# A change to a kernel

A Trainium2 kernel in Tile for eight cores. Each change is traced through the code before it is run; then its result is given, and at the end why.

## The inputs

From the reference program:

~~~python
D_MODEL = 1024
BATCH = 1
SEQ = 512
DEPTH = 2
DEC_BATCH = 1
DEC_SEQ = 512
PAST_LEN = 128
HEAD_DIM = 64
GRID_W = 64
NA_HEADS = 4
NA_WIN_H = 8
NA_WIN_W = 16
SW_HEADS = 4
SW_KV_HEADS = 2
SW_HALF_WINDOW = 128
SW_BLOCK = 128
DIL_PAIRS = ((128, 1), (512, 4), (2048, 16))
DIL_HEADS_PER_GROUP = 2
DIL_HEADS = DIL_HEADS_PER_GROUP * len(DIL_PAIRS)
DIFF_HEADS = 4
DIFF_HALF = HEAD_DIM // 2
DIFF_Q_BLOCK = 128
T5_BUCKETS = 32
T5_MAX_DIST = 128
T5_B0 = 0
T5_C0 = T5_B0 + SW_HEADS
T5_D0 = T5_C0 + DIL_HEADS
T5_HEADS = T5_D0 + DIFF_HEADS
A_W = 3 * NA_HEADS * HEAD_DIM
B_W = (SW_HEADS + 2 * SW_KV_HEADS) * HEAD_DIM
C_W = 3 * DIL_HEADS * HEAD_DIM
D_W = 3 * DIFF_HEADS * HEAD_DIM
PROJ_WIDTH = A_W + B_W + C_W + D_W
SPLIT_POINTS = (A_W, A_W + B_W, A_W + B_W + C_W)
MIX_WIDTH = (NA_HEADS + SW_HEADS + DIL_HEADS + DIFF_HEADS) * HEAD_DIM
D_FF = 2816
RMS_EPS = 1e-6
NEG_INF = -1e30
kernel_name = 'hybrid_parallel_heads_bidir_encoder'
_drawn_inputs = setup_float32
def setup_float32(seed: int = 0) -> dict:
    key = jax.random.key(0)
    ks = jax.random.split(key, 24)
    D = D_MODEL
    def nrm(k, shape, scale):
        return jax.random.normal(k, shape, jnp.float32) * scale
    return {
        'x_prompt': nrm(ks[0], (BATCH, SEQ, D), 1.0),
        'x_sample': nrm(ks[1], (DEC_BATCH, DEC_SEQ, D), 1.0),
        'c_prompt': nrm(ks[2], (BATCH, D), 1.0),
        'c_sample': nrm(ks[3], (DEC_BATCH, D), 1.0),
        'norm_attn_g': 1.0 + nrm(ks[4], (DEPTH, D), 0.05),
        'norm_ffn_g': 1.0 + nrm(ks[5], (DEPTH, D), 0.05),
        'w_ada': nrm(ks[6], (DEPTH, D, 6 * D), 0.5 * D ** -0.5),
        'b_ada': nrm(ks[7], (DEPTH, 6 * D), 0.02),
        'w_in': nrm(ks[8], (DEPTH, D, PROJ_WIDTH), D ** -0.5),
        'qkn_a': 1.0 + nrm(ks[9], (DEPTH, 2, HEAD_DIM), 0.05),
        'qkn_b': 1.0 + nrm(ks[10], (DEPTH, 2, HEAD_DIM), 0.05),
        'qkn_c': 1.0 + nrm(ks[11], (DEPTH, 2, HEAD_DIM), 0.05),
        'qkn_d': 1.0 + nrm(ks[12], (DEPTH, 2, DIFF_HALF), 0.05),
        'rpb_a': nrm(ks[13], (DEPTH, NA_HEADS, 2 * NA_WIN_H - 1, 2 * NA_WIN_W - 1), 0.1),
        'sink_b': nrm(ks[14], (DEPTH, SW_HEADS), 0.5),
        't5_table': nrm(ks[15], (T5_BUCKETS, T5_HEADS), 0.1),
        'lam_d': nrm(ks[16], (DEPTH, 4, DIFF_HALF), 0.1),
        'subln_d': 1.0 + nrm(ks[17], (DEPTH, HEAD_DIM), 0.05),
        'w_out': nrm(ks[18], (DEPTH, MIX_WIDTH, D), MIX_WIDTH ** -0.5),
        'w_up': nrm(ks[19], (DEPTH, D, 2 * D_FF), D ** -0.5),
        'conv_w': nrm(ks[20], (DEPTH, 3, 2 * D_FF), 0.3) + jnp.array([0.0, 1.0, 0.0], jnp.float32)[None, :, None],
        'conv_b': nrm(ks[21], (DEPTH, 2 * D_FF), 0.02),
        'w_down': nrm(ks[22], (DEPTH, D_FF, D), D_FF ** -0.5),
    }
def setup_float32(seed=0):
    import zlib
    import numpy as np
    out = dict(_drawn_inputs(seed))
    spreads = {}
    factors = {'norm_attn_g': 8.0,
     'qkn_a': 8.0,
     'qkn_b': 8.0,
     'qkn_c': 8.0,
     'qkn_d': 8.0,
     'rpb_a': 8.0,
     'sink_b': 8.0,
     't5_table': 8.0,
     'lam_d': 8.0,
     'subln_d': 7.085,
     'conv_b': 6.144}
    for name, (base, spread) in spreads.items():
        noise = np.random.default_rng([zlib.crc32(name.encode()), seed]).standard_normal(out[name].shape)
        drawn = base * np.exp(spread * noise) if base else spread * noise
        out[name] = __import__('jax').numpy.asarray(drawn.astype(out[name].dtype))
    for name, factor in factors.items():
        out[name] = (out[name] * factor).astype(out[name].dtype)
    return out
def setup_inputs():
    return {k: jnp.asarray(v).astype(jnp.bfloat16) for k, v in setup_float32(0).items()}
~~~

## The kernel

This version passes the check below. Parts that the changes do not touch are left out, as marked.

~~~python
import math
import numpy as np
import ml_dtypes
from concourse import bass, mybir
from concourse.libnrt import PhysicalAddress, logical_to_physical_core_id
from concourse.replica_groups import get_dma_mask_from_physical
F32 = mybir.dt.float32
F16 = mybir.dt.float16
I32 = mybir.dt.int32
BF = mybir.dt.bfloat16
ACT = mybir.ActivationFunctionType
ALU = mybir.AluOpType
AX = mybir.AxisListType
NARM = 512
NEG = -1e30
EPS = 1e-6
T5_THRESH = (1, 2, 3, 4, 5, 6, 7, 8, 12, 16, 23, 32, 46, 64, 91)
def input_shard_spec():
    return {}
def t5_bucket(rel):
    n = abs(int(rel))
    b = sum(1 for t in T5_THRESH if n >= t)
    return b + (16 if rel > 0 else 0)
# ... lines 24 to 27 left out
    ps = arm.pa.phys
# ... lines 29 to 38 left out
def consts_np():
# ... lines 40 to 53 left out
    oh = np.zeros((32, 1024), np.float32)
    for i in u:
        oh[t5_bucket(d[i]), i] = 1
# ... lines 57 to 94 left out
    return c
def send(cc, sem, src, slot):
    for arm in cc.tc.SwitchCoreId([mybir.EngineType.Pool], n=NARM):
        j, rt = routes(arm)
        cc.remote_dma_fused([
            bass.RemoteDMATransfer(
                dma_engine_mask=m, srcs=[src(jj)],
                dsts=[bass.Dst(slot(j), rid=pa.rid, pnc=pa.pnc, write_sem=sem.sem)])
            for jj, pa, m in rt])
def collective(tc, outs, sems):
    return tc.collective(replica_groups=[list(range(8))], alternate_barrier_sems=True, shared_outs=outs, sems=sems)
def kernel(tc, ins, outs):
# ... lines 107 to 113 left out
    V, S, G, T = nc.vector, nc.scalar, nc.gpsimd, nc.tensor
    cn = consts_np()
    dr = {k: nc.inline_tensor(np.ascontiguousarray(v), name="k_" + k) for k, v in cn.items()}
    with contextlib.ExitStack() as st:
        sb = st.enter_context(tc.sbuf_pool(name="sb", bufs=1))
        wk = st.enter_context(tc.sbuf_pool(name="wk", bufs=2))
        wk4 = st.enter_context(tc.sbuf_pool(name="wk4", bufs=4))
# ... lines 121 to 125 left out
        def mmt():
            return pmm.tile([128, 512], F32, name="mm")
        def ipt():
            return pip.tile([128, 512], F32, name="ip")
        crow = sb.tile([16, 128], BF, name="crow")
        for s, nm in enumerate(("c_prompt", "c_sample")):
            sy.dma_start(out=crow[8 * s:8 * s + 8, :], in_=ins[nm][0, :].rearrange("(k p) -> k p", p=128))
        ident = sb.tile([128, 128], F32, name="ident")
        S.dma_start(out=ident[:], in_=dr["ident"][:, :])
        grow = sb.tile([32, 128], BF, name="grow")
        S.dma_start(out=grow[0:16, :], in_=ins["norm_attn_g"][:, :].rearrange("l (k p) -> (l k) p", p=128))
        S.dma_start(out=grow[16:32, :], in_=ins["norm_ffn_g"][:, :].rearrange("l (k p) -> (l k) p", p=128))
        bada = sb.tile([1, 2, 768], BF, name="mr")
        wada = [None, None]
        def gated(bi, on):
            if on is not None:
                tc.add_manual_dep(bi.ins, on.ins.name, mybir.DependencyInfo(mybir.DependencyClass.Sync, mybir.DependencyReason.DATA),
                                  reason="the load stays behind the exchange")
        def load_ada(l, on=None):
            wada[l] = sb.tile([128, 8, 768], BF, name="wd")
            for hf in range(2):
                gated(sy.dma_start(out=wada[l][:, 4 * hf:4 * hf + 4, :],
                                   in_=ins["w_ada"][l, 512 * hf:512 * hf + 512, bass.ds(pid * 768, 768)].rearrange("(k p) n -> p k n", p=128)), on)
        xin = sb.tile([128, 2, 1024], BF, name="xn")
        for s, nm in enumerate(("x_prompt", "x_sample")):
            sy.dma_start(out=xin[:, s, :], in_=ins[nm][0, bass.ds(j * 128, 128), :].rearrange("(i c) d -> c i d", c=4))
        flag = sb.tile([128, 2], F32, name="flag")
        sy.dma_start(out=flag[:], in_=dr["flag"][bass.ds(pid, 1), :].broadcast_to([128, 2]))
        hsel = sb.tile([16, 640], BF, name="usAB")
# ... lines 155 to 157 left out
        selc = sb.tile([32, 8], F32, name="selc")
        sy.dma_start(out=selc[:], in_=dr["sel"][bass.ds(pid * 32, 32), :])
        wout = sb.tile([128, 9, 1024], BF, name="wout")
        W = {}
        HEADS = ((j * 64, 256), None, (2432 + j * 64, 256), (1280 + hh * 64, 384), (1408 + hh * 64, 384), (1536 + hh * 64, 384))
        def win_part(l, slots, on=None):
            for (t, h) in slots:
                if h == 1:
                    off = 768 + (j * 64 if t == 0 else 256 + 128 * (t - 1) + kv * 64)
                else:
                    off = HEADS[h][0] + HEADS[h][1] * t
                gated(sy.dma_start(out=W["in"][:, :, 6 * t + h, :],
                                   in_=ins["w_in"][l, :, bass.ds(off, 64)].rearrange("(k p) n -> p k n", p=128)), on)
        def new_win():
            W["in"] = sb.tile([128, 8, 18, 64], BF, name="win")
        def load_wout(l, on=None):
            w = ins["w_out"]
            for h, c0, c1, r in ((0, 0, 3, 0), (1, 0, 3, 256), (0, 1, 4, 896), (1, 1, 4, 512), (0, 2, 5, 640), (1, 2, 5, 768),
                                 (0, 6, 7, 128), (1, 6, 7, 384)):
                gated(sy.dma_start(out=wout[64 * h:64 * h + 64, c0:c1 + 1:c1 - c0, :],
                                   in_=w[l, r:r + 128, :].rearrange("(a p) n -> p a n", p=64)), on)
            gated(sy.dma_start(out=wout[:, 8, :], in_=w[l, 1024:1152, :]), on)
        def load_wup(l, on=None):
            w = ins["w_up"]
            wup = W["up"] = sb.tile([128, 8, 2, 640], BF, name="wup")
            wupm = W["upm"] = sb.tile([128, 8, 2, 64], BF, name="wupm")
            for h in range(2):
                gated(sy.dma_start(out=wup[:, :, h, :],
                                   in_=w[l, :, bass.ds(2816 * h + j * 704, 640)].rearrange("(k p) n -> p k n", p=128)), on)
            for h in range(2):
                gated(sy.dma_start(out=wupm[:, :, h, :],
                                   in_=w[l, :, bass.ds(2816 * h + j * 704 + 640, 64)].rearrange("(k p) n -> p k n", p=128)), on)
        def load_wd(l, on=None):
            w = ins["w_down"]
            wd = W["d"] = sb.tile([128, 6, 1024], BF, name="wd")
            gated(sy.dma_start(out=wd[:, 0:5, :], in_=w[l, bass.ds(704 * j, 640), :].rearrange("(c p) n -> p c n", p=128)), on)
            gated(sy.dma_start(out=wd[0:64, 5, :], in_=w[l, bass.ds(704 * j + 640, 64), :]), on)
        new_win()
        win_part(0, [(0, 2), (0, 3), (1, 2), (1, 3)] + [(2, h) for h in range(6)])
        oh = sb.tile([34, 1024], BF, name="g16")
        tT = sb.tile([16, 34], BF, name="tT")
        G.memset(tT[:], 0.0)
        S.dma_start(out=tT[14:16, :], in_=dr["tt"][:, :])
        S.dma_start(out=tT[0:14, 0:32], in_=ins["t5_table"][:, :].rearrange("b h -> h b"))
        S.dma_start(out=oh[:], in_=dr["oh"][:, :])
        ohc = sb.tile([34, 256], BF, name="ohc")
        S.dma_start(out=ohc[:], in_=dr["ohc"][:, :])
        s0 = sb.tile([128, 3, 3], F16, name="s0")
        b0 = sb.tile([38, 3, 2, 128], F16, name="b0")
        qrow = sb.tile([2, 2, 3, 128], BF, name="usD")
        amask = sb.tile([128, 64], BF, name="amask")
        lamr = sb.tile([128, 2, 4, 32], BF, name="lamr")
        sinkr = sb.tile([128, 2], BF, name="sinkr")
        subr = sb.tile([128, 2, 64], BF, name="subr")
# ... lines 212 to 225 left out
        scra = nc.dram_tensor("scr_a", (2, 128 * 1920), BF)
        biasA = sb.tile([128, 14, 64], BF, name="biasA")
        rpbt = sb.tile([128, 15, 31], BF, name="rr")
        def load_rpb(l):
            sy.dma_start(out=rpbt[:].rearrange("p a b -> p (a b)"),
                         in_=ins["rpb_a"][l, bass.ds(j, 1), :, :].rearrange("o a b -> o (a b)").broadcast_to([128, 465]))
        def build_bias_a(l):
            rr = rpbt
            rp = sb.tile([128, 15, 128], BF, name="rp")
            G.memset(rp[:], 0.0)
            G.tensor_copy(rp[0:64, 0:14, 112:128], rr[0:64, 1:15, 0:16])
            G.tensor_copy(rp[0:64, 1:15, 0:15], rr[0:64, 1:15, 16:31])
            G.tensor_copy(rp[64:128, 0:14, 48:79], rr[64:128, 0:14, :])
            sy.dma_start(out=scra[l, :].rearrange("(p f) -> p f", p=128), in_=rp[:].rearrange("p a b -> p (a b)"))
            for c in range(4):
                o = scra[l, 127 + 1919 * c:128 + 1919 * c]
                sy.dma_start(out=biasA[32 * c:32 * c + 32, :, :],
                             in_=bass.AP(tensor=o.tensor, offset=o.offset, ap=[[4 * 1919, 32], [128, 14], [1, 64]]))
        def mask_bias_a():
            G.tensor_tensor(biasA[:], biasA[:], amask[:].unsqueeze(1).broadcast_to([128, 14, 64]), ALU.add)
        wz = wk4.tile([128, 512], F16, name="P")
        V.memset(wz[:], 0.0)
        def warm(n, src, lhs):
            p = ipt()
            for _ in range(n):
                T.matmul(p[:], lhsT=lhs, rhs=src, start=True, stop=True)
        warm(5, wz[:], wz[:, 0:128])
        ident16 = sb.tile([128, 128], F16, name="ident16")
        V.tensor_copy(ident16[:], ident[:])
        one4 = sb.tile([1, 4], F16, name="one4")
        V.memset(one4[:, 0:2], 1.0)
        V.memset(one4[:, 2:4], 0.0)
        def colform(rows, n):
            r32 = wk.tile([n, 128], F32, name="cf%d" % n)
            V.tensor_copy(r32[:], rows)
            p = mmt()
            T.transpose(p[:, 0:n], r32[:], ident[0:n, 0:n])
            return p
        def rsqrt(y, m, shape, tag, eng=None):
            E = eng or V
            t = wk.tile(shape, F32, name="nt" + tag)
# ... lines 267 to 279 left out
        ct = sb.tile([128, 16], F32, name="ct")
        V.tensor_copy(ct[:], cp[:, 0:16])
        ce = sb.tile([128, 16], F32, name="ce")
# ... lines 283 to 286 left out
        sl = sb.tile([128, 8, 4], F16, name="sl")
# ... lines 288 to 290 left out
        gcol = sb.tile([128, 32], F32, name="gcol")
# ... lines 292 to 294 left out
        x = sb.tile([128, 1024], F32, name="x")
        def build_x():
            for hf in range(2):
                cs = slice(512 * hf, 512 * hf + 512)
                S.activation(x[:, cs], xin[:, 0, cs], ACT.Copy, scale=flag[:, 0:1])
                V.scalar_tensor_tensor(x[:, cs], xin[:, 1, cs], flag[:, 1:2], x[:, cs], ALU.mult, ALU.add)
        mall = [None, None]
        modc = [sb.tile([128, 4, 8], F32, name="modc%d" % l) for l in range(2)]
        gates = [[None, None], [None, None]]
        def ada(l):
            msb = sb.tile([4, 768], F32, name="hs")
# ... lines 306 to 313 left out
            ma = mall[l] = sb.tile([32, 768], F32, name="mall%d" % l)
# ... lines 315 to 318 left out
        def build_mod(l):
# ... lines 320 to 323 left out
            pc = wk.tile([128, 8, 6], F32, name="pc")
            V.tensor_copy(pc[:], p[:, 0:48].rearrange("p (o r) -> p r o", o=6))
            pf = pc[:].rearrange("p r o -> p (r o)")
            for i, m in enumerate((0, 1, 3, 4)):
                if i % 2 == 0:
                    V.tensor_copy(modc[l][:, i, :], pf[:, 8 * m:8 * m + 8])
                else:
                    n = i // 2
                    V.scalar_tensor_tensor(modc[l][:, i, :], pf[:, 8 * m:8 * m + 8], 1.0,
                                           gcol[:, 16 * n + 8 * l:16 * n + 8 * l + 8], ALU.add, ALU.mult)
        def build_gates(l, which=((0, 2), (1, 5))):
            ma = mall[l]
            for n, m in which:
                g = sb.tile([128, 1024], F16, name="gate%d" % n)
                c = 0
                while c < 1024:
                    r, o = divmod(1024 * m + c, 768)
                    w = min(768 - o, 1024 - c, 512)
                    p = mmt()
                    T.matmul(p[:, 0:w], lhsT=selc[:, r:r + 1].broadcast_to([32, 128]), rhs=ma[:, o:o + w], start=True, stop=True)
                    S.copy(g[:, c:c + w], p[:, 0:w])
                    c += w
                gates[l][n] = g
        qcol = sb.tile([128, 3, 2], F32, name="qcol")
        nlam = sb.tile([128, 2], F32, name="nlam")
        subg = sb.tile([128, 2, 64], F32, name="subg")
        sink = sb.tile([128, 2], F32, name="sink")
        nsink = sb.tile([128, 2], F32, name="nsink")
        def small_setup():
            qpr = sb.tile([2, 3, 128], F32, name="usAB")
            V.tensor_tensor(qpr[:], qrow[:, 0], qrow[:, 1], ALU.mult)
            V.tensor_scalar(qpr[:], qpr[:], 0.125, None, ALU.mult)
            V.tensor_scalar(qpr[:, 2, 0:64], qpr[:, 2, 0:64], 8.0 / math.sqrt(32.0), None, ALU.mult)
            p = mmt()
            for t in range(3):
                T.transpose(p[:, 2 * t:2 * t + 2], qpr[:, t, :], ident[0:2, 0:2])
            V.tensor_copy(qcol[:].rearrange("p a b -> p (a b)"), p[:, 0:6])
            lt = sb.tile([128, 2, 2, 32], F32, name="lt")
            lv = lamr[:].rearrange("p l (a b) e -> p l a b e", b=2)
            V.tensor_tensor(lt[:], lv[:, :, :, 0, :], lv[:, :, :, 1, :], ALU.mult)
            ls = sb.tile([128, 2, 2], F32, name="ls")
            V.tensor_reduce(ls[:], lt[:], AX.X, ALU.add)
            S.activation(ls[:], ls[:], ACT.Exp)
            V.tensor_tensor(nlam[:], ls[:, :, 1], ls[:, :, 0], ALU.subtract)
            for l in range(2):
                li = 0.8 - 0.6 * math.exp(-0.3 * l)
                V.tensor_scalar(nlam[:, l:l + 1], nlam[:, l:l + 1], -li, None, ALU.add)
                V.tensor_scalar(subg[:, l, :], subr[:, l, :], 1.0 - li, None, ALU.mult)
            V.tensor_copy(sink[:], sinkr[:])
            V.tensor_scalar(nsink[:], sink[:], -1.0, None, ALU.mult)
        bias = {}
        scr = nc.dram_tensor("scr_t5", (5, 128 * 1024), BF)
        t5b = sb.tile([34, 5, 128], BF, name="usC0")
        def bias_heads():
            for c0, w in ((0, 512), (512, 128)):
                p = ipt()
                T.matmul(p[0:34, 0:w], lhsT=tT[:], rhs=hsel[:, c0:c0 + w], start=True, stop=True)
                S.copy(t5b[:].rearrange("p a b -> p (a b)")[:, c0:c0 + w], p[0:34, 0:w])
        bvec = {}
        BT = ("B", "C0", "D", "C1", "C2")
        def bias_rows(i):
            cls = i >= 3
            if i != 4:
                bvec["v"] = wk.tile([128, 1024], BF, name="praw0" if i < 2 else "praw1")
            o0 = 256 if i == 4 else 0
            vec = bvec[i] = bvec["v"]
            for hf in range(1 if cls else 2):
                p = ipt()
                w = 256 if cls else 512
                T.matmul(p[:, 0:w], lhsT=t5b[:, i, :], rhs=(ohc if cls else oh)[:, w * hf:w * hf + w], start=True, stop=True)
                (V.tensor_copy if (i + hf) % 2 else S.copy)(vec[:, o0 + w * hf:o0 + w * hf + w], p[:, 0:w])
        def bias_write(i, on):
            if i >= 3:
                o0 = 256 * (i - 3)
                gated(sy.dma_start(out=scr[i, 0:128 * 256].rearrange("(p f) -> p f", p=128), in_=bvec[i][:, o0:o0 + 256]), on)
            else:
                gated(sy.dma_start(out=scr[i, :].rearrange("(p f) -> p f", p=128), in_=bvec[i][:]), on)
        for i in range(5):
            bias[BT[i]] = sb.tile([128, 128 if i >= 3 else 896], BF, name="bias" + BT[i])
        def bias_read(i):
            bt = bias[BT[i]]
            if i >= 3:
                sy.dma_start(out=bt[:], in_=scr[i, 127:127 + 128 * 255].rearrange("(p f) -> p f", p=128)[:, 0:128])
            else:
                o = scr[i, 127:128]
                sy.dma_start(out=bt[:], in_=bass.AP(tensor=o.tensor, offset=o.offset, ap=[[1023, 4], [4 * 1023, 32], [1, 896]]))
        ccol = [None, None]
        def load_conv(l):
            cr = sb.tile([44, 128], BF, name="cr")
            for h in range(2):
                o = 2816 * h + j * 704
                sy.dma_start(out=cr[20 * h:20 * h + 15, :],
                             in_=ins["conv_w"][l, :, bass.ds(o, 640)].rearrange("a (c p) -> a c p", p=128))
                sy.dma_start(out=cr[20 * h + 15:20 * h + 20, :],
                             in_=ins["conv_b"][l, bass.ds(o, 640)].rearrange("(c p) -> c p", p=128))
                sy.dma_start(out=cr[40:43, 64 * h:64 * h + 64], in_=ins["conv_w"][l, :, bass.ds(o + 640, 64)])
                sy.dma_start(out=cr[43:44, 64 * h:64 * h + 64],
                             in_=ins["conv_b"][l:l + 1, bass.ds(o + 640, 64)])
            return cr
        def build_conv(l, cr):
            p = colform(cr[:], 44)
            cc_ = sb.tile([128, 44], F32, name="ccol%d" % l)
            V.tensor_copy(cc_[:], p[:, 0:44])
            V.tensor_scalar(cc_[:, 20:40], cc_[:, 20:40], 0.5, None, ALU.mult)
            V.tensor_scalar(cc_[64:128, 40:44], cc_[64:128, 40:44], 0.5, None, ALU.mult)
            ccol[l] = cc_
        ssq = sb.tile([128, 2], F32, name="ssq")
        def square(hf):
            sq = sb.tile([128, 512], BF, name="sqj")
            S.activation(sq[:], x[:, 512 * hf:512 * hf + 512], ACT.Square, scale=1.0 / 32, accum_out=ssq[:, hf:hf + 1])
        def norm_scale():
            m = wk.tile([128, 1], F32, name="nm")
            V.scalar_tensor_tensor(m[:], ssq[:, 0:1], EPS, ssq[:, 1:2], ALU.add, ALU.add)
            r = wk.tile([128, 1], F32, name="nr")
            rsqrt(r[:], m[:], [128, 1], "1")
            xn = sb.tile([128, 1024], F32, name="xn")
            for hf in range(2):
                V.tensor_scalar(xn[:, 512 * hf:512 * hf + 512], x[:, 512 * hf:512 * hf + 512], r[:], None, ALU.mult)
            return xn
        def norm_turn(xn):
            ps = []
            for hf in range(2):
                p = mmt()
                for q in range(4):
                    k = 4 * hf + q
                    T.transpose(p[:, 128 * q:128 * q + 128], xn[:, 128 * k:128 * k + 128], ident[:])
                ps.append(p)
            return ps
        def modulate(l, n, ps, dst, halves=(0, 1)):
            for hh_ in halves:
                for q in range(4):
                    hf = q % 2
                    k = 4 * hh_ + q
                    src = ps[hh_][:, 128 * q:128 * q + 128].rearrange("p (c i) -> p i c", c=4)
                    d = dst[:, k, :].rearrange("p (i c) -> p i c", c=4)
                    sh, sc = modc[l][:, 2 * n, k:k + 1], modc[l][:, 2 * n + 1, k:k + 1]
                    if hf == 0:
                        S.activation(d, src, ACT.Identity, bias=sh, scale=sc)
                    else:
                        V.tensor_scalar(d, src, sc, sh, ALU.mult, ALU.add)
        vsb = sb.tile([128, 4, 4, 64], F16, name="vsb")
        vcl = sb.tile([128, 4, 128], F16, name="vcl")
        PEv, ACTv, DVEv = mybir.EngineType.PE, mybir.EngineType.Activation, mybir.EngineType.DVE
        ACC = {}
        qm = [sb.tile([128, 24], F32, name="qm%d" % i) for i in range(2)]
        qy = [sb.tile([128, 24], F32, name="qy%d" % i) for i in range(2)]
        qyr = [sb.tile([128, 4, 38], F16, name="qyr%d" % i) for i in range(2)]
# ... lines 471 to 473 left out
        def stat(n, w=4):
            if n not in ACC:
                ACC[n] = sb.tile([128, w], F32, name="st_" + n)
            return ACC[n]
        load_rpb(0)
        build_x()
# ... lines 480 to 488 left out
        cr = None
        for l in range(2):
            hs = sb.tile([128, 2, 8, 128], F16, name="hs")
            hr = sb.tile([128, 2, 4, 8, 128], F16, name="hrcv")
            ht = sb.tile([128, 8, 128], F32, name="ht")
            if l:
                xn = norm_scale()
                warm(8, rs[1][:, 3, :], ident16[:])
                ps = norm_turn(xn)
            else:
                ps = ps0
            with collective(tc, [hr[:, 0], hr[:, 1]], 3) as cc:
                for hf in range(2):
                    ks = slice(4 * hf, 4 * hf + 4)
                    modulate(l, 0, ps, hs[:, 0], (hf,))
                    send(cc, cc.sems[hf], lambda jj: hs[:, 0, ks], lambda r: hr[:, 0, r, ks])
                modulate(l, 0, ps, ht)
                for hf in range(2):
                    V.tensor_tensor(hs[:, 1, 4 * hf:4 * hf + 4, :], ht[:, 4 * hf:4 * hf + 4, :],
                                    hs[:, 0, 4 * hf:4 * hf + 4, :], ALU.subtract)
                send(cc, cc.sems[2], lambda jj: hs[:, 1], lambda r: hr[:, 1, r])
                for hf in range(2):
                    cc.wait_inc(cc.sems[hf], 16, acquire=[hr[:, 0, :, 4 * hf:4 * hf + 4]])
                cc.wait_inc(cc.sems[2], 16, acquire=[hr[:, 1]])
            if l == 0:
                bias_rows(1)
                bias_rows(0)
                bias_rows(3)
                bias_rows(4)
                small_setup()
            else:
                build_conv(1, cr)
                build_gates(1, ((1, 5),))
            warm(4, hs[:, 0, 0:4, :], ident16[:])
            vraw = sb.tile([128, 4, 128], F16, name="vraw")
            gate0 = [None]
            def vproj(r):
                p = mmt()
                for k in range(8):
                    T.matmul(p[:, 0:384], lhsT=hr[:, 0, r, k, :], rhs=W["in"][:, k, 12:18, :], start=(k == 0), stop=(k == 7))
                S.copy(vsb[:, r, :, :], p[:, 0:256].rearrange("p (a b) -> p a b", b=64))
                S.copy(vraw[:, r, :], p[:, 256:384])
            def vperm():
                p = mmt()
                for c in range(4):
                    for r in range(4):
                        T.matmul(p[32 * r:32 * r + 32, 128 * c:128 * c + 128], lhsT=ident16[:, c:128:4], rhs=vraw[:, r, :],
                                 start=True, stop=True)
                V.tensor_copy(vcl[:].rearrange("p a b -> p (a b)"), p[:])
            qkh = sb.tile([128, 6, 512], F16, name="g16")
            qkl = sb.tile([128, 6, 512], F16, name="gr")
            acc = {}
            raw = {}
            def proj_items(t):
                def piece(z, hf, k0):
                    def f():
                        if hf == 0 and k0 == 0:
                            acc[z] = ipt()
                        for k in range(k0, k0 + 4):
                            m0 = 6 * z + (0, 4, 2)[t]
                            g0 = T.matmul(acc[z][:], lhsT=W["in"][:, k, m0:m0 + 2, :], rhs=hr[:, hf, :, k, :],
                                          start=(hf == 0 and k == 0), stop=(hf == 1 and k == 7))
                            gate0[0] = gate0[0] or g0
                        if hf == 1 and k0 == 4:
                            sq = wk.tile([128, 512], F16, name="sqk%d" % z)
                            S.activation(sq[:], acc[z][:], ACT.Square, scale=0.125)
                            pr = wk.tile([128, 512], F32, name="praw%d" % z)
                            S.activation(pr[:], acc[z][:], ACT.Copy, scale=qcol[:, t, l:l + 1] if z == 0 else 1.0)
                            raw[(t, z)] = (sq, pr)
                    return f
                return [piece(z, hf, k0) for z in range(2) for hf in range(2) for k0 in (0, 4)]
            def norm_items(t):
                n = 3 if t == 2 else 2
                box = {}
                m, y, yr = qm[t % 2], qy[t % 2], qyr[t % 2]
                def f1():
                    pm = mmt()
                    for z in range(2):
                        for r in range(4):
                            T.matmul(pm[:, 6 * r + 3 * z:6 * r + 3 * z + n], lhsT=raw[(t, z)][0][:, 128 * r:128 * r + 128],
                                     rhs=s0[:, t, 0:n], start=True, stop=True)
                    mv = m[:].rearrange("p (a b) -> p a b", b=3)
                    pv = pm[:, 0:24].rearrange("p (a b) -> p a b", b=3)
                    V.tensor_scalar(mv[:, :, 0:n], pv[:, :, 0:n], EPS, None, ALU.add)
                    E = V if t == 2 else G
                    rsqrt(y[:], m[:], [128, 24], "q", None if t == 2 else G)
                    yv = y[:].rearrange("p (a b) -> p a b", b=6)
                    E.tensor_copy(yr[:, :, 0:6], yv)
                    E.tensor_tensor(yr[:, :, 32:38], yv, yr[:, :, 0:6], ALU.subtract)
                def f2():
                    pt = mmt()
                    pv = pt[:].bitcast(F16)
                    for r in range(4):
                        T.transpose(pv[0:38, 128 * r:128 * r + 128], yr[:, r, :], ident16[:])
                    rr = wk.tile([38, 512], F16, name="rrow")
                    V.tensor_copy(rr[:], pv[0:38, 0:512])
                    box["rr"] = rr
                def views(z):
                    a = raw[(t, z)][1][:]
                    if t == 1:
                        return (lambda h: h.rearrange("p (c u) -> p c u", c=4)), a.rearrange("p (u c) -> p c u", c=4)
                    if z == 0:
                        return (lambda h: h.rearrange("p (b c i) -> p b c i", b=4, c=4)), a.rearrange("p (b i c) -> p b c i", b=4, c=4)
                    return (lambda h: h), a
                def f3():
                    for z in range(2):
                        pb = mmt()
                        T.matmul(pb[:], lhsT=b0[:, t, z, :], rhs=box["rr"][:], start=True, stop=True)
                        pr = raw[(t, z)][1]
                        V.tensor_tensor(pr[:], pr[:], pb[:], ALU.mult)
                        drip()
                        view, src = views(z)
                        S.copy(view(qkh[:, 2 * t + z, :]), src)
                def f4():
                    for z in range(2):
                        view, src = views(z)
                        V.tensor_tensor(view(qkl[:, 2 * t + z, :]), src, view(qkh[:, 2 * t + z, :]), ALU.subtract)
                        drip()
                return [f1, f2, f3, f4]
            micro = []
            def drip(n=2):
                for _ in range(n):
                    if micro:
                        micro.pop(0)()
            ms1 = sb.tile([128, 4, 256], F16, name="ms1")
            ms2 = sb.tile([128, 4, 128], F16, name="ms2")
# ... lines 615 to 621 left out
            NEGS = {"D0": lambda b: junk[:, b:b + 1], "D1": lambda b: junk[:, 4 + b:5 + b], "A": lambda b: junk[:, b:b + 1],
                    "B": lambda b: nB[:, b:b + 1], "C0": lambda b: n3[:, b, 0, 0:1]}
            DENS = {"D0": lambda b: dD[:, 0, b:b + 1], "D1": lambda b: dD[:, 1, b:b + 1], "A": lambda b: dAB[:, b, 0:1],
                    "B": lambda b: dAB[:, b, 1:2], "C0": lambda b: n3[:, b, 0, 1:2]}
            cur = {}
            def score(ps):
                for i in range(3):
                    for (p, a0, a1, tt, q0, kk, ww) in ps:
                        qa = (qkl if i == 1 else qkh)[a0:a1, 2 * tt, q0:q0 + 128]
                        ka = (qkl if i == 2 else qkh)[a0:a1, 2 * tt + 1, kk:kk + ww]
                        T.matmul(p, lhsT=qa, rhs=ka, start=(i == 0), stop=(i == 2))
            def probs(p, bi, init, ng, ds_, P):
                V.tensor_tensor_reduce(p, p, bi, -1.0, init, ALU.add, ALU.min, ng)
                S.activation(P, p, ACT.Exp, bias=ng, scale=-1.0, accum_out=ds_)
                drip()
            def dense_step(maps, ui, last, early=None):
                box = {}
                def f_s():
                    ps = []
                    for (nm, r0, r1, t, b, lo_, hi_, bi, init, u) in maps:
                        w = 128 * (hi_ - lo_)
                        ps.append((mmt()[:, 0:w], r0, r1, t, 128 * b, 128 * lo_, w))
                    score(ps)
                    box["P"] = []
                    for (p, *_, w), (nm, r0, r1, t, b, lo_, hi_, bi, init, u) in zip(ps, maps):
                        P = wk4.tile([128, 512], F16, name="P")
                        probs(p, bi, init, NEGS[nm](b), DENS[nm](b), P[:, 0:w])
                        box["P"].append(P)
                def f_t():
                    pt = ppt.tile([128, 2, 512], F16, name="pt")
                    PT = box["PT"] = wk.tile([128, 2, 512], F16, name="PT")
                    for m, (P, (nm, r0, r1, t, b, lo_, hi_, bi, init, u)) in enumerate(zip(box["P"], maps)):
                        for q in range(hi_ - lo_):
                            T.transpose(pt[:, m, 128 * q:128 * q + 128], P[:, 128 * q:128 * q + 128], ident16[:])
                    ws = [128 * (mp[6] - mp[5]) for mp in maps]
                    if ws[0] == ws[1]:
                        V.tensor_copy(PT[:, :, 0:ws[0]], pt[:, :, 0:ws[0]])
                    else:
                        for m in range(2):
                            V.tensor_copy(PT[:, m, 0:ws[m]], pt[:, m, 0:ws[m]])
                    if early:
                        early()
                    drip()
                def f_p():
                    if ui not in cur:
                        cur[ui] = pu.tile([128, 2, 4, 64], F32, name="u")
                    U = cur[ui]
                    for m, (nm, r0, r1, t, b, lo_, hi_, bi, init, u) in enumerate(maps):
                        vi = {"A": 0, "B": 1, "D0": 2, "D1": 2, "C0": 3}[nm]
                        for q in range(hi_ - lo_):
                            T.matmul(U[:, u, b, :], lhsT=box["PT"][:, m, 128 * q:128 * q + 128], rhs=vsb[:, lo_ + q, vi, :],
                                     start=(q == 0), stop=(q == hi_ - lo_ - 1))
                    if ui == "AB":
                        last(U)
                    elif last:
                        us = cur["us" + ui] = sb.tile([128, 2, 4, 64], F32, name="us" + ui)
                        if ui == "C0":
                            S.copy(us[:, 0], U[:, 0])
                        else:
                            S.copy(us[:], U[:])
                        last()
                return f_s, f_t, f_p
            nd = sb.tile([128, 4, 2, 2], F32, name="nd")
            def class_step(last, mid):
                box = {}
                def f_s():
                    ps = [mmt(), mmt()]
                    box["P"] = Ps = [wk4.tile([128, 512], F16, name="P") for _ in range(2)]
                    for c in range(4):
                        cs = slice(128 * c, 128 * c + 128)
                        score([(ps[m][:, cs], 64 * m, 64 * m + 64, 1, 128 * c, 128 * c, 128) for m in range(2)])
                    mid()
                    for c in range(4):
                        cs = slice(128 * c, 128 * c + 128)
                        for m in range(2):
                            probs(ps[m][:, cs], bias["C%d" % (m + 1)][:], 1e30, nd[:, c, m, 0:1], nd[:, c, m, 1:2], Ps[m][:, cs])
                def f_t():
                    pt = ppt.tile([128, 2, 512], F16, name="pt")
                    PT = box["PT"] = wk.tile([128, 2, 512], F16, name="PT")
                    for m in range(2):
                        for c in range(4):
                            T.transpose(pt[:, m, 128 * c:128 * c + 128], box["P"][m][:, 128 * c:128 * c + 128], ident16[:])
                    V.tensor_copy(PT[:], pt[:])
                def f_p():
                    U = mmt()[:].rearrange("p (m b d) -> p m b d", m=2, b=4)
# ... lines 707 to 720 left out
            uc = sb.tile([128, 2, 4, 64], F32, name="uc")
            full = lambda b: (0, 4)
            band = lambda b: (max(0, b - 1), min(4, b + 2))
            def toep(nm, b, lo_, hi_):
                return bias[nm][:, 384 - 128 * b + 128 * lo_:384 - 128 * b + 128 * hi_]
            def early_d():
                rd = stat("rd", 8)
                micro.append(lambda: V.reciprocal(rd[:], stat("dD", 8)[:]))
                micro.append(lambda: V.tensor_scalar(rd[:, 4:8], rd[:, 4:8], nlam[:, l:l + 1], None, ALU.mult))
# ... lines 730 to 737 left out
                def rest():
                    V.tensor_reduce(sD[:], us[:, 1], AX.X, ALU.add)
                    G.tensor_tensor(us[:, 0], us[:, 0], subg[:, l, :].unsqueeze(1).broadcast_to([128, 4, 64]), ALU.mult)
                    G.tensor_scalar(sD[:], sD[:], 1.0 / 64, EPS, ALU.mult, ALU.add)
                    rsqrt(rD[:], sD[:], [128, 4], "d", G)
                    G.tensor_tensor(ms1[:, :, 0:64], us[:, 0], rD[:].unsqueeze(2).broadcast_to([128, 4, 64]), ALU.mult)
                return rest
            def early_ab(b):
                S.activation(eB[:, b:b + 1], nB[:, b:b + 1], ACT.Exp, bias=sink[:, l:l + 1])
                micro.append(lambda: V.tensor_tensor(dAB[:, b, 1:2], eB[:, b:b + 1], dAB[:, b, 1:2], ALU.add))
                micro.append(lambda: V.reciprocal(rAB[:, b, :], dAB[:, b, :]))
            def fin_ab(b, U):
                micro.append(lambda: V.tensor_tensor(ms2[:, b, :].rearrange("p (m d) -> p m d", m=2), U[:, :, b, :],
                                                     rAB[:, b, :].unsqueeze(2).broadcast_to([128, 2, 64]), ALU.mult))
# ... lines 752 to 766 left out
                def out():
                    G.tensor_tensor(ms1[:, :, 64:128], us[:, 0], wg[:, :, 0].unsqueeze(2).broadcast_to([128, 4, 64]), ALU.mult)
                    for m in range(2):
                        G.tensor_tensor(ms1[:, :, 128 + 64 * m:192 + 64 * m], uc[:, m],
                                        wg[:, :, m + 1].unsqueeze(2).broadcast_to([128, 4, 64]), ALU.mult)
                    send(cc, cc.sems[0], lambda jj: ms1[:, jj, :], lambda r: mr1[:, r, :])
# ... lines 773 to 775 left out
            for b in range(4):
                steps.append(dense_step([
                    ("D%d" % m, 32 * m, 32 * m + 32, 2, b, 0, 4, toep("D", b, 0, 4), 1e30, m) for m in range(2)],
                    "D", (lambda: later.append(fin_d())) if b == 3 else None, early_d if b == 3 else None))
            for bb in (0, 2):
                steps.append(dense_step([
                    ("C0", 64, 128, 2, b, *band(b), toep("C0", b, *band(b)), 1e30, 0) for b in (bb, bb + 1)],
                    "C0", (lambda: None) if bb == 2 else None))
            steps.append(class_step(fin_c, lambda: (ny[1](), ny[2]())))
            for b in range(4):
                lo_, hi_ = band(b)
                steps.append(dense_step([
                    ("A", 0, 64, 0, b, 0, 4, biasA[:, 6 - 2 * b:14 - 2 * b, :].rearrange("p a b -> p (a b)"), 1e30, 0),
                    ("B", 64, 128, 0, b, lo_, hi_, toep("B", b, lo_, hi_), nsink[:, l:l + 1], 1)],
                    "AB", (lambda U, b=b: fin_ab(b, U)), (lambda b=b: early_ab(b))))
            px, pz, py = proj_items(2), proj_items(1), proj_items(0)
            nx, nz, ny = norm_items(2), norm_items(1), norm_items(0)
            mr1 = sb.tile([128, 4, 256], F16, name="mr1")
            mr2 = sb.tile([128, 4, 128], F16, name="mr2")
            for i in (0, 4, 1, 5, 2, 3, 6, 7):
                px[i]()
            if l == 0:
                win_part(0, [(t, h) for h in (4, 5) for t in range(2)], gate0[0])
                for i in (2, 1, 3, 4, 0):
                    bias_write(i, gate0[0])
                win_part(0, [(t, h) for h in (0, 1) for t in range(2)], gate0[0])
                for i in (2, 1, 3, 4, 0):
                    bias_read(i)
                build_bias_a(0)
                load_wout(0, gate0[0])
                load_ada(1, gate0[0])
            load_wup(l, gate0[0])
            vproj(0)
            nx[0]()
            vproj(1)
            vproj(2)
            nx[1]()
            vproj(3)
            pz[0]()
            nx[2]()
            vperm()
            pz[1]()
            nx[3]()
            pz[2]()
            gf = [[lambda: build_gates(0, ((0, 2),))], [lambda: build_gates(0, ((1, 5),))]] if l == 0 else [[], []]
            fills = [[pz[3], pz[4], pz[5], mask_bias_a], [pz[6], pz[7], py[0], nz[0]], [py[1], py[2], py[3]],
                     [nz[1], py[4], py[5], py[6], nz[2]], [py[7], nz[3], ny[0]], [], [ny[3]], *gf]
            n = len(steps)
            with collective(tc, [mr1[:], mr2[:]], 2) as cc:
                for i in range(n + 2):
# ... lines 826 to 831 left out
                    todo, later[:] = later[:], []
                    if 0 <= i - 2 < n:
                        steps[i - 2][2]()
                    if i >= 5:
                        warm(3, qkh[:, 4, :], ident16[:])
                    for f in todo:
                        f()
                drip(99)
                send(cc, cc.sems[1], lambda jj: ms2[:, jj, :], lambda r: mr2[:, r, :])
                for i, m in ((0, mr1), (1, mr2)):
                    cc.wait_inc(cc.sems[i], 16, acquire=[m[:]])
            if l == 0:
                cr = load_conv(0)
            mt = sb.tile([128, 9, 128], F16, name="mt")
            dd = sb.tile([128, 128], F16, name="dd")
            V.tensor_copy(dd[:].rearrange("p (a b) -> p a b", a=2), mr1[:, 2:4, 0:64])
            parts = [[(mr1[:, 0, 0:128], 1), (mr1[:, 0, 128:256], 2), (mr1[:, 1, 0:128], 4), (mr1[:, 1, 128:256], 5), (dd[:], 8)],
                     [(mr2[:, 0, :], 0), (mr2[:, 1, :], 3), (mr2[:, 2, :], 6), (mr2[:, 3, :], 7)]]
            def residual(p, n, hf):
                t = wk.tile([128, 512], F32, name="praw0")
                cs = slice(512 * hf, 512 * hf + 512)
                V.tensor_tensor(t[:], p[:], gates[l][n][:, cs], ALU.mult)
                (V if hf else G).tensor_tensor(x[:, cs], x[:, cs], t[:], ALU.add)
                square(hf)
            po = [mmt(), mmt()]
# ... lines 857 to 869 left out
            hs2 = sb.tile([128, 8, 128], F16, name="hs")
# ... lines 871 to 873 left out
            h2 = sb.tile([128, 4, 8, 128], F16, name="hrcv")
# ... lines 875 to 884 left out
            else:
                prm = sb.tile([128, 128], F32, name="ms1")
                prm16 = sb.tile([128, 128], F16, name="ms2")
# ... lines 888 to 891 left out
            g16 = sb.tile([128, 4, 6, 128], F16, name="g16")
            up0 = [None]
            def up(lhs, ks=range(8), p=None):
                p = p or mmt()
                for k in ks:
                    g0 = T.matmul(p[:], lhsT=lhs(k), rhs=h2[:, :, k, :], start=(k == 0), stop=(k == 7))
                    up0[0] = up0[0] or g0
                return p
            def conv(p, cw, o):
                S.activation(o[:], p[:], ACT.Identity, bias=cw[3], scale=cw[1])
                V.scalar_tensor_tensor(o[:, 1:512], p[:, 0:511], cw[0], o[:, 1:512], ALU.mult, ALU.add)
                V.scalar_tensor_tensor(o[:, 0:511], p[:, 1:512], cw[2], o[:, 0:511], ALU.mult, ALU.add)
            def canon(a):
                return a.rearrange("p (b i c) -> p b c i", b=4, c=4)
            def flat(a):
                return a.rearrange("p (b c i) -> p b c i", b=4, c=4)
            def blk(a):
                return a.rearrange("p (b t) -> p b t", b=4)
# ... lines 910 to 913 left out
            def glu(c, act, fin):
                n = 128 if c < 5 else 64
                uv = wk.tile([128, 512], F32, name="praw0")
                ug = wk.tile([128, 512], F32, name="praw1")
# ... lines 918 to 933 left out
                def act2():
                    th = box["th"] = wk.tile([128, 512], F32, name="PT")
                    S.activation(flat(th[0:n, :]), canon(ug[0:n, :]), ACT.Tanh)
                    pr = box["pr"] = wk.tile([128, 512], F32, name="pr")
                    (V if c == 4 else G).tensor_tensor(flat(pr[0:n, :]), canon(uv[0:n, :]), canon(ug[0:n, :]), ALU.mult)
                def fin2():
                    V.scalar_tensor_tensor(g16[0:n, :, c, :], blk(box["th"][0:n, :]), 1.0, blk(box["pr"][0:n, :]), ALU.add, ALU.mult)
                return act2, fin2
            rs = [sb.tile([128, 4, 512], F16, name=n_) for n_ in ("hs", "xn")]
            rr_ = sb.tile([128, 2, 4, 512], F16, name="rr_")
            if l == 1:
                xb = sb.tile([128, 1024], BF, name="ht")
            def down(hf, b, p, cs):
                for c in cs:
                    kk = 128 if c < 5 else 64
                    T.matmul(p[:], lhsT=g16[0:kk, b, c, :], rhs=W["d"][0:kk, c, 512 * hf:512 * hf + 512],
                             start=(c == 5), stop=(c == 4))
            def shed(hf, b, p):
                if b % 2:
                    S.copy(rs[hf][:, b, :], p[:])
                else:
                    V.tensor_copy(rs[hf][:, b, :], p[:])
            if l == 1:
                xall = sb.tile([128, 2, 8, 512], BF, name="win")
                G.memset(xall[:].bitcast(F32), 0.0)
            with collective(tc, [rr_[:, 0], rr_[:, 1]] + ([xall[:, 0], xall[:, 1]] if l else []), 4 if l else 2) as cc:
# ... lines 960 to 984 left out
                for hf in range(2):
                    cc.wait_inc(cc.sems[hf], 16, acquire=[rr_[:, hf]])
                if l == 0:
                    build_mod(1)
# ... lines 989 to 995 left out
                for hf in range(2):
# ... lines 997 to 1003 left out
                    t = wk.tile([128, 512], F32, name="praw0")
# ... lines 1005 to 1017 left out
        for hf in range(2):
# ... lines 1019 to 1023 left out
~~~

## The check

Each version is built for the chip and then run in the instruction-level simulator with its race detector on. The run must end, and the outputs must be finite and agree with the reference within bounds. A version can fail by a data race, a semaphore race, a deadlock, NaN or inf, wrong values, a read of memory that it has not written, or a refusal by the build. The simulator fills memory that was never written with NaN and refuses most reads of bytes that still belong to an earlier tile. Tile gives a tile its slot at its first write; tiles of one tag take their slots in the order in which the code first writes them, while other ready work may be reordered; a deadlock over slots is found when the kernel is built.

## Change 1, to the kernel above

~~~diff
--- before.py
+++ after.py
@@ -349,15 +349,18 @@
         subg = sb.tile([128, 2, 64], F32, name="subg")
         sink = sb.tile([128, 2], F32, name="sink")
         nsink = sb.tile([128, 2], F32, name="nsink")
-        def small_setup():
+        def setup_q():
             qpr = sb.tile([2, 3, 128], F32, name="usAB")
             V.tensor_tensor(qpr[:], qrow[:, 0], qrow[:, 1], ALU.mult)
             V.tensor_scalar(qpr[:], qpr[:], 0.125, None, ALU.mult)
             V.tensor_scalar(qpr[:, 2, 0:64], qpr[:, 2, 0:64], 8.0 / math.sqrt(32.0), None, ALU.mult)
+            return qpr
+        def setup_qcol(qpr):
             p = mmt()
             for t in range(3):
                 T.transpose(p[:, 2 * t:2 * t + 2], qpr[:, t, :], ident[0:2, 0:2])
             V.tensor_copy(qcol[:].rearrange("p a b -> p (a b)"), p[:, 0:6])
+        def setup_rest():
             lt = sb.tile([128, 2, 2, 32], F32, name="lt")
             lv = lamr[:].rearrange("p l (a b) e -> p l a b e", b=2)
             V.tensor_tensor(lt[:], lv[:, :, :, 0, :], lv[:, :, :, 1, :], ALU.mult)
@@ -441,20 +444,20 @@
                 V.tensor_scalar(xn[:, 512 * hf:512 * hf + 512], x[:, 512 * hf:512 * hf + 512], r[:], None, ALU.mult)
             return xn
         def norm_turn(xn):
-            ps = []
+            ps = [mmt(), mmt()]
             for hf in range(2):
-                p = mmt()
                 for q in range(4):
                     k = 4 * hf + q
-                    T.transpose(p[:, 128 * q:128 * q + 128], xn[:, 128 * k:128 * k + 128], ident[:])
-                ps.append(p)
+                    o = 256 * hf + 128 * (q % 2)
+                    T.transpose(ps[q // 2][:, o:o + 128], xn[:, 128 * k:128 * k + 128], ident[:])
             return ps
         def modulate(l, n, ps, dst, halves=(0, 1)):
             for hh_ in halves:
-                for q in range(4):
-                    hf = q % 2
+                for q in (0, 2, 1, 3):
+                    hf = q // 2
                     k = 4 * hh_ + q
-                    src = ps[hh_][:, 128 * q:128 * q + 128].rearrange("p (c i) -> p i c", c=4)
+                    o = 256 * hh_ + 128 * (q % 2)
+                    src = ps[hf][:, o:o + 128].rearrange("p (c i) -> p i c", c=4)
                     d = dst[:, k, :].rearrange("p (i c) -> p i c", c=4)
                     sh, sc = modc[l][:, 2 * n, k:k + 1], modc[l][:, 2 * n + 1, k:k + 1]
                     if hf == 0:
@@ -511,15 +514,9 @@
                     cc.wait_inc(cc.sems[hf], 16, acquire=[hr[:, 0, :, 4 * hf:4 * hf + 4]])
                 cc.wait_inc(cc.sems[2], 16, acquire=[hr[:, 1]])
             if l == 0:
-                bias_rows(1)
-                bias_rows(0)
-                bias_rows(3)
-                bias_rows(4)
-                small_setup()
-            else:
-                build_conv(1, cr)
-                build_gates(1, ((1, 5),))
-            warm(4, hs[:, 0, 0:4, :], ident16[:])
+                qpr = setup_q()
+                setup_rest()
+            warm(8, hs[:, 0, 0:4, :], ident16[:])
             vraw = sb.tile([128, 4, 128], F16, name="vraw")
             gate0 = [None]
             def vproj(r):
@@ -631,8 +628,9 @@
                         ka = (qkl if i == 2 else qkh)[a0:a1, 2 * tt + 1, kk:kk + ww]
                         T.matmul(p, lhsT=qa, rhs=ka, start=(i == 0), stop=(i == 2))
             def probs(p, bi, init, ng, ds_, P):
-                V.tensor_tensor_reduce(p, p, bi, -1.0, init, ALU.add, ALU.min, ng)
-                S.activation(P, p, ACT.Exp, bias=ng, scale=-1.0, accum_out=ds_)
+                sc = wk4.tile([128, 512], F32, name="sc")[:, 0:P.shape[1]]
+                V.tensor_tensor_reduce(sc, p, bi, -1.0, init, ALU.add, ALU.min, ng)
+                S.activation(P, sc, ACT.Exp, bias=ng, scale=-1.0, accum_out=ds_)
                 drip()
             def dense_step(maps, ui, last, early=None):
                 box = {}
@@ -792,32 +790,47 @@
             nx, nz, ny = norm_items(2), norm_items(1), norm_items(0)
             mr1 = sb.tile([128, 4, 256], F16, name="mr1")
             mr2 = sb.tile([128, 4, 128], F16, name="mr2")
-            for i in (0, 4, 1, 5, 2, 3, 6, 7):
+            for n, i in enumerate((0, 4, 1, 5, 2, 3, 6, 7)):
                 px[i]()
+                if l == 0 and n == 2:
+                    setup_qcol(qpr)
             if l == 0:
+                bias_write(2, gate0[0])
                 win_part(0, [(t, h) for h in (4, 5) for t in range(2)], gate0[0])
-                for i in (2, 1, 3, 4, 0):
-                    bias_write(i, gate0[0])
+                bias_read(2)
                 win_part(0, [(t, h) for h in (0, 1) for t in range(2)], gate0[0])
-                for i in (2, 1, 3, 4, 0):
+            vproj(0)
+            nx[0]()
+            vproj(1)
+            vproj(2)
+            if l == 0:
+                bias_rows(1)
+            nx[1]()
+            vproj(3)
+            if l == 0:
+                bias_rows(3)
+                bias_rows(4)
+            pz[0]()
+            nx[2]()
+            vperm()
+            pz[1]()
+            if l == 0:
+                bias_rows(0)
+            nx[3]()
+            pz[2]()
+            if l == 0:
+                for i in (1, 3, 4, 0):
+                    bias_write(i, None)
+                for i in (1, 3, 4, 0):
                     bias_read(i)
                 build_bias_a(0)
                 load_wout(0, gate0[0])
                 load_ada(1, gate0[0])
             load_wup(l, gate0[0])
-            vproj(0)
-            nx[0]()
-            vproj(1)
-            vproj(2)
-            nx[1]()
-            vproj(3)
-            pz[0]()
-            nx[2]()
-            vperm()
-            pz[1]()
-            nx[3]()
-            pz[2]()
-            gf = [[lambda: build_gates(0, ((0, 2),))], [lambda: build_gates(0, ((1, 5),))]] if l == 0 else [[], []]
+            if l == 0:
+                gf = [[lambda: build_gates(0, ((0, 2),))], [lambda: build_gates(0, ((1, 5),))]]
+            else:
+                gf = [[lambda: build_gates(1, ((1, 5),))], [lambda: build_conv(1, cr)]]
             fills = [[pz[3], pz[4], pz[5], mask_bias_a], [pz[6], pz[7], py[0], nz[0]], [py[1], py[2], py[3]],
                      [nz[1], py[4], py[5], py[6], nz[2]], [py[7], nz[3], ny[0]], [], [ny[3]], *gf]
             n = len(steps)
@@ -832,7 +845,7 @@
                     todo, later[:] = later[:], []
                     if 0 <= i - 2 < n:
                         steps[i - 2][2]()
-                    if i >= 5:
+                    if 5 <= i < n:
                         warm(3, qkh[:, 4, :], ident16[:])
                     for f in todo:
                         f()
~~~

### Trace

1. The diff, in order.
- `small_setup` is split into `setup_q` (tile `qpr`, tag `usAB`), `setup_qcol` (one `mmt` bank, writes `qcol`) and `setup_rest`.
- `norm_turn` takes both `mmt` tiles first; transpose (hf, q) goes to `ps[q // 2]` at column `256*hf + 128*(q % 2)`.
- `modulate` reads by that rule; ScalarE takes q = 0, 1 and VectorE q = 2, 3.
- After the first exchange, `bias_rows`, `build_conv(1, cr)` and `build_gates(1, ...)` are removed, and warm goes from 4 to 8.
- `probs` gets tile `sc`, `[128, 512]` F32, tag `sc` in `wk4`; the add goes to `sc` instead of back into PSUM.
- `setup_qcol(qpr)` runs inside the px loop at n == 2.
- `bias_rows(1), (3), (4), (0)` move between the vproj/nx/pz items; writes and reads of scr follow; write 2 and read 2 come first.
- For l = 1, gates and conv move into `gf`. The warm in the step loop stops at i < n.

2. Does the new layout of the transposes match its reader? hf = 0, q = 0: `ps[0][:, 0:128]`; the reader with hh_ = 0, q = 0 takes `ps[0]`, o = 0. hf = 0, q = 3: `ps[1]`, 128; reader the same. hf = 1, q = 2: `ps[1]`, 256; reader `ps[1]`, 256. The last, hf = 1, q = 3: `ps[1]`, 384, reader the same, and k = 7 on both sides. ScalarE reads only `ps[0]` and VectorE only `ps[1]`, so the two readers are on separate banks. The maker of `ps0` is in an omitted line.

3. Is `qcol` written before it is read? px order is 0, 4, 1, 5, 2, 3, 6, 7. At n == 2 item 1 has run, then `setup_qcol` writes `qcol`. Its first reader, `scale=qcol[:, t, l:l + 1]`, is in `px[3]`, at n == 5. `qpr` shares `usAB` with `hsel`, whose reader `bias_heads` precedes any use of `t5b`. `qpr` is made only for l = 0 and used only there. In order.

4. The `n` of `enumerate` is overwritten by `n = len(steps)` before the step loop: 4 + 2 + 1 + 4 = 11. No stale count remains.

5. Could the moved `bias_rows` lock up over slots of `praw0` and `praw1` (two each)? praw0 is written in the order pr(2,0), rows 1, rows 0. Rows 0 needs rows 1 or pr(2,0) released. `bias_write(1, None)` does not need rows 0, and rows 1 has a free slot, so it can go ahead and free it. Rows 4 writes columns 256:512 of the rows 3 tile. No cycle there.

6. Tag `g16` has one slot and holds `oh`, then `qkh`. `qkh` is first written in `nx[2]`, by `S.copy(view(qkh...))`, while `bias_rows(0)` still reads `oh` after it in the code. The copy must therefore be held until two later matmuls on `oh` have run. Does that close a cycle? Those matmuls need `t5b`, `oh` and an `ipt` bank; the copy of the first needs praw0, freed by `bias_write(1)`, which does not need `qkh`. `pz[0]` holds one `ipt` bank and the px interleaving shows that at least two exist. So an order exists in which rows 0 goes ahead of `nx[2]`'s copy, since other ready work may be reordered. A risk, not a demonstrated fault.

7. Is `sc` legal in `probs`? VectorE reads one PSUM tensor (`p`) and one SBUF tensor (`bi`) and writes SBUF F32, and ScalarE reads `sc`. The Trainium skill's PSUM page allows at most one tensor input from PSUM, which holds. The width `P.shape[1]` is w for a dense step and 128 for a class step, so every byte read was written.

8. What does `sc` cost? 512 × 4 = 2048 bytes, four slots: 8192 bytes per partition, in its own tag. The remaining room must be added up. Printed tags of `sb`, in bytes:
- wd 12288, wout 18432, win 18432, wup 20480, wupm 2048, hrcv 16384: 88064.
- g16 6144, gr 6144, hs 4096, ht 4096, xn 4096, x 4096, rr_ 8192: 36864, running 124928.
- mall0/1 6144, gate0/1 4096, mr 3072, rp 3840, rr 930, biasA 1792, biasB/C0/D 5376, biasC1/C2 512: 25762, running 150690.
- usC0 2048, usD 2048, usAB 1536, uc 2048, ms1 2048, ms2 1024, mr1 2048, mr2 1024, vsb 2048, vcl 1024, vraw 1024, mt 2304, dd 256, sqj 1024: 21504, running 172194.
- crow 256, grow 256, ident 512, ident16 256, ohc 512, b0 1536, lamr 512, subr 256, subg 512, lt 512, amask 128, cr 256, ccol0/1 352, modc 256, qm/qy/qyr 992, gcol/ct/ce/sl 320: 7424, running 179618, and near 179.9 thousand with the tiny tiles.

9. `wk`, two slots each: praw0 and praw1 8192, sqk0 and sqk1 4096, PT 4096, pr 4096, rrow 2048, cf44 1024, pc 384: 23936. Running about 203,800. `wk4` P: 4 × 1024 = 4096, giving about 207,900 before the change, without the omitted tiles.

10. The limit: the Trainium skill's SBUF page gives 224 KiB active less 16 KiB of descriptor scratch, about 208 KiB = 212,992 bytes. Before the change the printed tags leave about 5,000 bytes, which agrees with a kernel that builds. With `sc`: about 207,900 + 8,192 = 216,100, over by about 3,100, before rounding and before any omitted tile.

11. Does another hunk give space back? `qpr`, `lt`, `ls` and the bias vectors keep their tags and sizes; no tag is removed, and no `wk` or `wk4` slot count changes. All three printed pools are entered on one `ExitStack` and stay open together, so their areas cannot overlap. The growth is uncompensated.

12. Remaining: `build_gates(1, ...)` in `gf` runs before gate 1 is read in layer 1, and its tag's earlier reader is layer 0. `build_conv(1, cr)` uses the `cr` current at l = 1; its loader is in an omitted line. `bias_read` of each i follows its write through the same scr rows. The shorter warm loop only drops dummy matmuls.

13. Weighing: the space overflow needs no schedule and would be met when the pools are laid out, ahead of the possible slot trouble on `g16`. The uncertainty is the exact limit, since it is given as about 208 KiB. The forecast is that the build refuses the kernel for lack of SBUF space.

Verdict before the run: the build refuses it (chance of passing: 24 in 100).

### Result

The version was refused by the build.

~~~text
ValueError: Not enough space for pool "wk4" with 12 kb per partition, max_allocated=0 in MemoryType.SB. There was 5.5 kb per partition left
Pool allocated at kernel.py:139
~~~

## Trying a fix

Steps 8 to 11 found this fault: the 12 kb asked for "wk4" are 4 kb of `P` and 8 kb of `sc`, against 5.5 kb left. Lending `sc` the tag `pr` of `wk`, which printed lines use only in `glu`, adds no bytes and keeps the PSUM relief.

~~~diff
--- before.py
+++ after.py
@@ -629,5 +629,5 @@
                         T.matmul(p, lhsT=qa, rhs=ka, start=(i == 0), stop=(i == 2))
             def probs(p, bi, init, ng, ds_, P):
-                sc = wk4.tile([128, 512], F32, name="sc")[:, 0:P.shape[1]]
+                sc = wk.tile([128, 512], F32, name="pr")[:, 0:P.shape[1]]
                 V.tensor_tensor_reduce(sc, p, bi, -1.0, init, ALU.add, ALU.min, ng)
                 S.activation(P, sc, ACT.Exp, bias=ng, scale=-1.0, accum_out=ds_)
~~~

`wk4` falls back to 4 kb and fits in the 5.5 kb left, while `pr` already holds two slots of 2 kb. Each `sc` is released after one exponential, which needs no later write of `sc`, so its two slots cannot lock. The remaining risk is the `g16` handover of step 6, where `bias_rows(0)` must pass the first copy into `qkh`; an order exists through `bias_write(1, None)`. Left-out uses of `pr` are a smaller risk. Chance of passing: 73 in 100.

The patched version deadlocked.

~~~text
concourse.bass_interp.DeadlockException: Deadlock detected!
Tile g16_1953 (needed by I-2118, InstTensorCopy from kernel.py::598) is waiting for a slot of tag 'g16' (without tag= or offset=, a tile's tag is its name) of pool 'sb' (bufs=1); all of that tag's slots are held by g16_153.
Tile ip_2149 (needed by I-2150, InstMatmult from kernel.py::396) is waiting for a slot of tag 'ip' (without tag= or offset=, a tile's tag is its name) of pool 'pip' (bufs=2); all of that tag's slots are held by ip_2110, ip_2146.
If the tiles on a line above must be live at the same time, raise bufs= for their tag or give some of them another tag.
Core 0, ins I-2122, InstTensorCopy from kernel.py::598 deadlocked waiting for instruction I-2118, InstTensorCopy from kernel.py::598 to start in instruction I-2122
[cut]
~~~

### A second try, on top of the first

The space fault is gone; the deadlock it hid now shows, at the handover step 6 doubted. Tag `g16` is still held by `oh` (g16_153) when the first copy into `qkh`, I-2118, wants it. `bias_rows(0)`, moved behind `nx[2]`, reads `oh` in two matmuls. The second, I-2150, wants a third `ip` bank: the open accumulator of `pz[0]` likely holds ip_2110, and the first matmul ip_2146. That bank is emptied by `S.copy`, which the code puts behind I-2118 on ScalarE. So the copy waits for the matmul and the matmul for the copy. The message is cut afterwards. A repair must put every reader of `oh` ahead of `nx[2]`. Before `pz[0]` both banks can rotate; `praw0` then needs `bias_write(1, None)` to release the rows 1 tile.

~~~diff
--- before.py
+++ after.py
@@ -806,4 +806,5 @@
             if l == 0:
                 bias_rows(1)
+                bias_write(1, None)
             nx[1]()
             vproj(3)
@@ -811,14 +812,13 @@
                 bias_rows(3)
                 bias_rows(4)
+                bias_rows(0)
             pz[0]()
             nx[2]()
             vperm()
             pz[1]()
-            if l == 0:
-                bias_rows(0)
             nx[3]()
             pz[2]()
             if l == 0:
-                for i in (1, 3, 4, 0):
+                for i in (3, 4, 0):
                     bias_write(i, None)
                 for i in (1, 3, 4, 0):
~~~

All matmuls on `oh` now precede the first write of `qkh`, and no projection accumulator is open during them. The rows 0 tile takes the `praw0` slot that `bias_write(1, None)` frees; the transfers ahead of that write wait at most for the first projection matmul. No bytes are added. What remains is a later slot cycle or a race in the left-out lines, or in the moved layer 1 gates and convolution. Chance of passing: 77 in 100.

The patched version passed the check.

The run confirms both cures for the check; the patched version was not run on a chip. Whether `bias_write(1, None)` had to move was not tested alone. The patch gives up two of the four `sc` slots and the place of `bias_rows(0)` between `pz[1]` and `nx[3]`. The first forecast's "an order exists" failed. The second's "wait at most for the first projection matmul" is false: `bias_read(2)`, ahead of that write, also waits for the write of its own row. Its "A repair must put every reader of `oh` ahead of `nx[2]`" is too strong: the run shows that this order works, not that no other repair would.

## Why change 1 failed

Two rules decide the case. A pool must fit whole in the SBUF that the pools before it leave; a slice such as `[:, 0:P.shape[1]]` narrows the view and not the tile, and a new name in `wk4` is paid for four times. Before the change `probs` wrote its sum back into PSUM, so `wk4` held only `P` among the printed tags and fitted.

The second rule: in a tag with one slot, the next tile's first write waits for every use of the tile before it, those further down the code included. Such a late use must not itself depend on work that stands behind that write. Before the change the calls of `bias_rows` after the first exchange stood ahead of the projections, so the readers of `oh` came before the first write of `qkh`, with no accumulator of `pz[0]` open. The change put `bias_rows(0)` behind `nx[2]`, and both protections went.

On a chip. The build refuses this version, so no program exists and nothing reaches a chip.

The trace in hindsight. The forecast of a refusal was right, and steps 8 to 11 decided it. Step 10's "over by about 3,100" excludes rounding and the omitted tiles, as it says; the message puts the shortfall at 6.5 kb, so the doubt of step 13 about the exact limit did not matter.

Step 6 saw that the copy into `qkh` must wait for two later matmuls on `oh`, but its conclusion "So an order exists in which rows 0 goes ahead" did not hold: the first patched version deadlocked there. It named the copy of the first matmul but asked only for its `praw0` slot, not for its place on ScalarE behind the first write of `qkh`. The message shows both `ip` banks held and the write of `qkh` waiting; that this `S.copy` is the link between them is read from the code, since the message is cut before it. Step 13's "possible slot trouble on `g16`" was a real second fault, hidden by the first. Steps 2 and 12 leave the maker of `ps0` and the loader of `cr` to omitted lines; the patched version passed with both unchanged.

To carry over. When a change adds a tile under a new name to a pool with several buffers, multiply the tile's full bytes, not those of its slice, by `bufs` and compare with the room left; a tag of the same size that is idle at that time, as `pr` here, costs no space. When a change moves a reader of a tile in a one-slot tag past the next tile's first write, follow what that reader needs, down to the copy that frees its PSUM bank.
